# A change to a kernel

A Trainium2 kernel in raw Bass. Each change is traced through the code before it is run; then its result is given, and at the end why.

## The inputs

From the reference program:

~~~python
D_MODEL = 1024
BATCH = 1
SEQ = 512
DEPTH = 2
N_A_LAYERS = DEPTH // 2
N_B_LAYERS = DEPTH - N_A_LAYERS
EXPAND = 2
D_A = EXPAND * D_MODEL
POOL_WINDOWS = (2, 4, 8, 16)
N_POOL_GROUPS = len(POOL_WINDOWS)
POOL_GW = D_A // N_POOL_GROUPS
ATTN_PAIRS = ((128, 1), (512, 4), (2048, 16))
N_GROUPS = len(ATTN_PAIRS)
N_HEADS = 16
HEAD_DIM = D_MODEL // N_HEADS
D_B = N_HEADS * HEAD_DIM
BLK = 128
DN_ALPHA = (2 * DEPTH) ** 0.25
DN_BETA = (8 * DEPTH) ** -0.25
LN_EPS = 1e-5
NEG_INF = -1e30
DEPTH_2 = 1
MIX_W = 1024
CONV_K = 3
CONV_GROUPS = 8
HEAD_DIM_2 = 64
N_KV = 4
HPG = N_HEADS // N_KV
KV_W = N_KV * HEAD_DIM_2
L_CMP = 32
STRIDE_CMP = 16
CMP_HIDDEN = 128
L_SEL = 64
N_SEL_BLOCKS = 16
WINDOW = 512
Q_BLOCK = 16
CHUNK = 128
GM_GROUPS = 8
GM_GW = MIX_W // GM_GROUPS
N_BRANCH = 3
EPS = 1e-6
NEG = -1e30
A_OFF = 0
A_COLS = 4 * MIX_W
B_OFF = A_OFF + A_COLS
B_COLS = 2 * MIX_W + 6 * KV_W + 3 * N_HEADS
C_OFF = B_OFF + B_COLS
C_COLS = 3 * MIX_W
G_OFF = C_OFF + C_COLS
def setup_inputs(seed=0):
    out = dict(first_inputs(seed))
    for name, value in second_inputs(seed + 1).items():
        if name != "x":
            out[name + "_2"] = value
    for name, value in third_inputs(seed + 2).items():
        if name != "x":
            out[name + "_3"] = value
    return out
def setup_inputs(seed=0):
    import zlib
    import numpy as np
    out = dict(_drawn_inputs(seed))
    spreads = {}
    factors = {'norm2_w_3': 3.184}
    for name, (base, spread) in spreads.items():
        noise = np.random.default_rng([zlib.crc32(name.encode()), seed]).standard_normal(out[name].shape)
        drawn = base * np.exp(spread * noise) if base else spread * noise
        out[name] = __import__('jax').numpy.asarray(drawn.astype(out[name].dtype))
    for name, factor in factors.items():
        out[name] = (out[name] * factor).astype(out[name].dtype)
    return out
~~~

## The kernel

This version passes the check below. Parts that the changes do not touch are left out, as marked.

~~~python
import math
import numpy as np
import concourse.bass as bass
from concourse import mybir
from contextlib import ExitStack
F32 = mybir.dt.float32
F32R = mybir.dt.float32r
ACT = mybir.ActivationFunctionType
ALU = mybir.AluOpType
AX = mybir.AxisListType
P = 128
S = 512
D = 1024
KT = D // P
# ... lines 15 to 61 left out
def hybrid_jobs():
# ... lines 63 to 71 left out
    early = early_gates()
    post = [(n, m) for n in ("g1", "br0", "br1", "gv", "u", "gz", "g2", "br2", "o")
            for m in range(KT) if (n, m) not in early]
# ... lines 75 to 95 left out
def build(nc, d, out_t):
# ... lines 97 to 99 left out
    with ctx:
# ... lines 101 to 114 left out
        def sem(name):
            phase_sems.append(nc.alloc_semaphore(name=name))
            return phase_sems[-1]
# ... lines 118 to 133 left out
        psum = ctx.enter_context(nc.psum_tensor("psum", [P, 8, S], F32))
# ... lines 135 to 199 left out
        def keep_low(pool, t, j, hi, hi_in, lo_in):
            pool.wait_ge(hi_in, j + 1)
            nc.gpsimd.tensor_tensor(lo_part(t), ring[:, t % RING * 1024:(t % RING + 1) * 1024],
                                    hi[j % len(hi)].bitcast(F32), ALU.subtract)
            pool.drain().then_inc(lo_in, 1)
        def keep_store(sp, t, j, hi, lo_in, kept, to):
            sp.wait_ge(lo_in, j + 1)
            sp.dma_start(half_store[to, 0], hi[j % len(hi)].bitcast(F32)).then_inc(kept, 16)
            sp.dma_start(half_store[to, 1], lo_part(t).bitcast(F32)).then_inc(kept, 16)
        def halve_tiles(pool, t0, n):
            for t in range(t0, t0 + n):
                i = split_no[t]
                src = ring[:, t % RING * 1024:(t % RING + 1) * 1024]
                pool.wait_ge(w_in[t % RING], 16 * (t // RING + 1))
                if i - NHI in split_tiles:
                    pool.wait_ge(w_used, split_tiles[i - NHI] + 1)
                if t == 0:
                    nc.gpsimd.tensor_scalar(hi_part(t)[:, 0:256], src[:, 0:256], 1.0, 1.0, ALU.mult, ALU.mult)
                    pool.drain()
                    nc.gpsimd.tensor_tensor(lo_part(t)[:, 0:256], src[:, 0:256], hi_part(t)[:, 0:256].bitcast(F32),
                                            ALU.subtract)
                    pool.drain().then_inc(first_part, 1)
                    nc.gpsimd.tensor_scalar(hi_part(t)[:, 256:], src[:, 256:], 1.0, 1.0, ALU.mult, ALU.mult)
                    pool.drain()
                    nc.gpsimd.tensor_tensor(lo_part(t)[:, 256:], src[:, 256:], hi_part(t)[:, 256:].bitcast(F32),
                                            ALU.subtract)
                    pool.drain().then_inc(w_split, 1)
                    continue
                nc.gpsimd.tensor_scalar(hi_part(t), src, 1.0, 1.0, ALU.mult, ALU.mult)
                pool.drain()
                nc.gpsimd.tensor_tensor(lo_part(t), src, hi_part(t).bitcast(F32), ALU.subtract)
                pool.drain().then_inc(w_split, 1)
        def parts_of(t, width=P):
            return (w.rearrange("p (b m) -> p b m", m=width) for w in (hi_part(t), lo_part(t)))
        def three(out, w_hi, w_lo, a_hi, a_lo, start, stop):
            nc.tensor.matmul(out, w_hi, a_hi, start=start, stop=False)
            nc.tensor.matmul(out, w_hi, a_lo, start=False, stop=False)
            return nc.tensor.matmul(out, w_lo, a_hi, start=False, stop=stop)
        def tile_columns(pe, t, bank, hi, lo, k0=0, n_k=KT, lo_sem=None, kept=None, midway=None,
                         ks=range(KT)):
            pe.wait_ge(w_split, split_no[t] + 1)
            w_hi, w_lo = parts_of(t)
            if k0 + ks[0] == 0:
                bank_take(pe, bank)
            for k in ks:
                if lo_sem is not None:
                    pe.wait_ge(lo_sem, k0 + k + 1)
                if kept is not None and k == KT - 1:
                    pe.wait_ge(*kept)
                last = three(psum[:, bank], w_hi[:, k], w_lo[:, k], hi[k0 + k], lo[k0 + k],
                             k0 + k == 0, k0 + k == n_k - 1)
                if midway is not None and k == ks[0] + 1:
                    midway()
            if ks[-1] == KT - 1:
                last.then_inc(w_used, 1 if kept is None else 2)
        def tiles_together(pe, jobs, hi, lo, lo_sem):
            parts = []
            for t, bank in jobs:
                pe.wait_ge(w_split, split_no[t] + 1)
                bank_take(pe, bank)
                parts.append((bank, *parts_of(t)))
            for k in range(KT):
                pe.wait_ge(lo_sem, k + 1)
                for i, (bank, w_hi, w_lo) in enumerate(parts):
                    last = three(psum[:, bank], w_hi[:, k], w_lo[:, k], hi[k], lo[k], k == 0, k == KT - 1)
                    if k == KT - 1:
                        last.then_inc(w_used, 1)
        def singles(t0, n):
            return [as_r(t0 + i, 1) for i in range(n)]
        mod2 = small[:, 16:40]
        a_col, g_col = small[:, 40:48], small[:, 48:56]
        mod3 = small[:, 88:184].rearrange("p (m i) -> p m i", i=2)
        row_used, row_last = [0] * ROW_SLOTS, [0] * ROW_SLOTS
        b_ada = par[:, PCOL["b_ada"]:PCOL["b_ada"] + 24]
        def residual_norm(block, w0, per_out, a_hi, a_lo, a_sem, resid, z, h, h_hi, h_lo, sq0, scale_of,
                          bias_of, name, begun=0, square_next=None, before_finish=None):
            SUMMED = KT - 1 if square_next is None else KT - 2
            st = tiles(sq0 + 2, 2)
            sq = [tiles(t, 1)[:, 0] for t in (50, 51, 52, 53, sq0, sq0 + 1)]
            sq_sum, shift_sq = (tiles(t, 1)[:, 0] for t in (54, 55))
            HELD = 4
            n_w = 1 + KT - begun if begun else KT * per_out
            rest_done, held_in, late_in = sem(name + "rest_done"), sem(name + "held"), sem(name + "late")
            sq_added, sq_total = sem(name + "sq_added"), sem(name + "sq_total")
            centre_in, shift_in, shift_sq_in = sem(name + "centre"), sem(name + "shift"), sem(name + "shift_sq")
# ... lines 285 to 290 stand in the diff
            def out_bank(m):
                return 6 if begun and m == begun else m % 4
            def tiles_used(m):
                return w0 + (1 + max(0, m + 1 - begun) if begun else (m + 1) * per_out)
            @block.sync
            def _(sp):
                load_tiles(sp, w0 + RING, n_w)
            @block.gpsimd
            def _(pool):
                halve_tiles(pool, w0, n_w)
                for k in range(1, SUMMED):
                    pool.wait_ge(squared, k + 1)
# ... lines 303 to 312 stand in the diff
                    bank_take(pe, 4)
                    pe.wait_ge(held_in, 1)
                    nc.tensor.matmul(psum[:, 4], mean_d, st[:, 1], start=True, stop=True).then_inc(centre_in, 1)
                AHEAD = 3
                for m in range(KT):
                    midway = held_mean if m == KT - 2 else None
                    if m < begun:
                        if m == 0:
                            pe.wait_ge(a_sem, AHEAD)
                            tile_columns(pe, w0 + 1, out_bank(begun), a_hi, a_lo, ks=range(AHEAD))
                            pe.wait_ge(w_split, split_no[w0] + 1)
                            pe.wait_ge(a_sem, KT)
                        w_hi, w_lo = parts_of(w0)
                        bank_take(pe, m % 4)
                        three(psum[:, m % 4], w_hi[:, m], w_lo[:, m], a_hi[KT - 1], a_lo[KT - 1], True,
                              True).then_inc(rest_done if m < begun - 1 else w_used, 1)
                    elif begun:
                        tile_columns(pe, w0 + 1 + m - begun, out_bank(m), a_hi, a_lo, midway=midway,
                                     ks=range(AHEAD if m == begun else 0, KT))
                    else:
                        for part in range(per_out):
                            tile_columns(pe, w0 + m * per_out + part, m % 4, a_hi, a_lo, part * KT,
                                         per_out * KT, a_sem if m == 0 else None,
                                         midway=midway if part == 0 else None)
                bank_take(pe, 7)
                pe.wait_ge(late_in, 1)
                nc.tensor.matmul(psum[:, 7], mean_d, st[:, 1], start=True, stop=False)
                pe.wait_ge(centred, KT)
                nc.tensor.matmul(psum[:, 7], mean_d, z[:, KT - 1], start=False, stop=True).then_inc(shift_in, 1)
                bank_take(pe, 5)
                for k in range(SUMMED, KT - 1):
                    pe.wait_ge(squared, k + 1)
                    nc.tensor.matmul(psum[:, 5], mean_d, sq[k % 6], start=(k == SUMMED), stop=False)
                pe.wait_ge(sq_total, 1)
                nc.tensor.matmul(psum[:, 5], mean_d, sq_sum, start=(SUMMED == KT - 1), stop=False)
                pe.wait_ge(squared, KT)
                nc.tensor.matmul(psum[:, 5], mean_d, sq[(KT - 1) % 6], start=False, stop=True).then_inc(power_in, 1)
                stay_busy(pe, 6, 5 if square_next is None else 4)
            @block.vector
            def _(dve):
                def finish(m):
                    if before_finish is not None:
                        before_finish(dve, m)
                    if begun and m < begun - 1:
                        dve.wait_ge(rest_done, m + 1)
                    else:
                        dve.wait_ge(w_used, tiles_used(m))
                    if m < begun:
                        nc.vector.tensor_tensor(z[:, m], z[:, m], psum[:, m % 4], ALU.add).then_inc(bk_free[m % 4], 1)
                    else:
                        nc.vector.scalar_tensor_tensor(z[:, m], resid[:, m], ALPHA, psum[:, out_bank(m)],
                                                       ALU.mult, ALU.add).then_inc(bk_free[out_bank(m)], 1)
                def centre(k):
                    nc.vector.scalar_tensor_tensor(z[:, k], psum[:, 4], -KT / HELD, z[:, k], ALU.mult,
                                                   ALU.add).then_inc(centred, 1)
                def unshift(k):
                    nc.vector.tensor_tensor(z[:, k], z[:, k], psum[:, 7], ALU.subtract)
                def scale(k):
                    nc.vector.scalar_tensor_tensor(z[:, k], z[:, k], scale_of(k), psum[:, 5], ALU.mult,
                                                   ALU.mult).then_inc(scaled_k, 1)
                def low(k):
                    if h_lo is None:
                        return
                    dve.wait_ge(h_hi_in, k + 1)
                    nc.vector.scalar_tensor_tensor(h_lo[k], z[:, k], bias_of(k), h_hi[k].bitcast(F32),
                                                   ALU.add, ALU.subtract).then_inc(h_lo_in, 1)
                finish(0)
                for m in range(1, HELD):
                    finish(m)
                    dve.drain()
                    nc.vector.tensor_tensor(st[:, 1], st[:, 1] if m > 1 else z[:, 0], z[:, m], ALU.add)
                dve.drain().then_inc(held_in, 1)
                for m in range(HELD, KT - 2):
                    finish(m)
                dve.drain()
                dve.wait_ge(centre_in, 1)
                for k in range(KT - 2):
                    centre(k)
                finish(KT - 2)
                dve.drain()
                centre(KT - 2)
                nc.vector.tensor_tensor(st[:, 1], z[:, HELD], z[:, HELD + 1], ALU.add)
                nc.vector.scalar_tensor_tensor(z[:, KT - 1], psum[:, 4], -KT / (HELD * ALPHA), resid[:, KT - 1],
                                               ALU.mult, ALU.add).then_inc(bk_free[4], 1)
                dve.drain()
                nc.vector.tensor_tensor(st[:, 1], st[:, 1], z[:, KT - 2], ALU.add).then_inc(late_in, 1)
                dve.wait_ge(w_used, tiles_used(KT - 1))
                nc.vector.scalar_tensor_tensor(z[:, KT - 1], z[:, KT - 1], ALPHA, psum[:, (KT - 1) % 4],
                                               ALU.mult, ALU.add).then_inc(centred, 1)
                dve.drain().then_inc(bk_free[(KT - 1) % 4], 1)
# ... lines 403 to 413 stand in the diff
                dve.wait_ge(rooted_s, 1)
# ... lines 415 to 424 stand in the diff
                low(KT - 1)
                dve.sem_inc(bk_free[5], 1)
            @block.scalar
            def _(act):
                def shifted(k):
                    nc.scalar.activation(h[:, k], z[:, k], ACT.Identity, bias=bias_of(k)).then_inc(h_late_in, 1)
                nc.scalar.preload_act_table_set(LN_EXP)
                for k in range(KT):
                    act.wait_ge(centred, k + 1)
                    if k >= 6:
                        act.wait_ge(sq_added, k - 5)
# ... lines 436 to 441 stand in the diff
                nc.scalar.activation(psum[:, 5], st[:, 0], ACT.Exp, scale=-0.5).then_inc(rooted_s, 1)
                if square_next is None:
                    for k in range(KT):
                        act.wait_ge(scaled_k, k + 1)
                        nc.scalar.activation(h_hi[k], z[:, k], ACT.Identity, bias=bias_of(k)).then_inc(h_hi_in, 1)
                        nc.scalar.activation(h[:, k], z[:, k], ACT.Identity, bias=bias_of(k))
                else:
                    for k in range(KT):
                        act.wait_ge(scaled_k, k + 1)
                        square_next(act, k, z[:, k], bias_of(k))
                    last_shifts.append((h_in, h_late_in, shifted))
            return h_lo_in if square_next is None else last_shifts[0]
        row_in_s, row_read = [], []
        def row_fetch(eng, j, s, at):
            if row_used[s]:
                eng.wait_ge(row_read[0], row_last[s])
            eng.dma_start(arena[:, at * S:at * S + 1024], d["mod_rows"][j]).then_inc(row_in_s[s], 16)
            row_used[s] += 1
            row_last[s] = j + 1
        def row_dot(dve, j, s, use, at, junk, i, vec):
            dve.wait_ge(row_in_s[s], 16 * use)
            return nc.vector.scalar_tensor_tensor(arena[:, junk * S:junk * S + 1024],
                                                  arena[:, at * S:at * S + 1024], 1.0, vec, ALU.mult, ALU.mult,
                                                  accum_out=mod3[:, j, i:i + 1] if j < ROWS_MOD else
                                                  mod2[:, j - ROWS_MOD:j - ROWS_MOD + 1])
        def first_block(block):
            x_in = tiles(0, KT)
            x_hi, x_lo = singles(8, 8), singles(16, 8)
            pl = tiles(40, 16)
            p_hi, p_lo = singles(24, 16), singles(40, 16)
            sg = tiles(60, 16)
            g_hi, g_lo = singles(8, 16), singles(60, 16)
            PADS = 16
            WID = PADS + S
            ubuf = [arena[:, 56 * S + b * WID:56 * S + (b + 1) * WID] for b in range(2)]
            sbuf = [arena[:, 56 * S + 2 * WID:56 * S + 3 * WID], arena[:, 76 * S:76 * S + WID]]
            NEAR = 2 * P
            dist0 = arena[:, 76 * S:76 * S + NEAR + 3]
            dist12 = arena[:, 76 * S + S + 4:76 * S + S + 260]
            ubuf_ones = arena[:, 40 * S:41 * S]
            x_got = [sem(f"x_got{k}") for k in range(KT)]
            con_got, par_got = sem("con_got"), sem("par_got")
            x_hi_in, x_lo_in = sem("x_hi_in"), sem("x_lo_in")
            u_in, u_free, pads = sem("u_in"), sem("u_free"), sem("pads")
            p_raw, p_hi_in, p_lo_in = sem("p_raw"), sem("p_hi_in"), sem("p_lo_in")
            grp_half, g_raw, g_hi_in, g_lo_in = sem("grp_half"), sem("g_raw"), sem("g_hi_in"), sem("g_lo_in")
            dist_in = sem("dist_in")
            C0, W0, V0, Q0 = 32, 40, 56, 80
            O0 = Q0 + 56 + KEPT_FIRST
            keeps = first_keeps()
            keep_hi = [as_r(74, 2)]
            keep_hi_in, keep_lo_in, kept_in = sem("f_keep_hi"), sem("f_keep_lo"), sem("f_kept")
            def keeps_to(f):
                return sum(k <= f for k in keeps)
            def q_at(p, i):
                return Q0 + 7 * p + i + (keeps_to(7 * (p - 1) + i) if p else 0)
            def keep_at(j):
                p, i = divmod(keeps[j], 7)
                return q_at(p + 1, i) - 1
            row_in_s.extend(sem(f"row_in{s}") for s in range(ROW_SLOTS))
            row_read.append(sem("row_read"))
            cb_in, cb_ready, cr_in, cr_ready = sem("cb_in"), sem("cb_ready"), sem("cr_in"), sem("cr_ready")
            cb = arena[:, 56 * S:60 * S]
            c3_row, c2_row = arena[:, 60 * S:62 * S], arena[:, 62 * S:64 * S]
            row_at_1, junk_1 = (40, 42, 44, 46, 32, 34, 36), 38
            row_at_2 = (64, 66, 68, 70, 72)
            LATE_SLOTS = len(row_at_2)
            to_split(0, Q0)
            for p in range(KT):
                for i in range(7):
                    to_split(q_at(p, i), 1)
            to_split(O0, 9 + 2)
            @block.sync
            def _(sp):
                load_tiles(sp, 0, 1)
                for k in range(KT):
                    sp.dma_start(x_in[:, k], d["x_t"][k * P:(k + 1) * P]).then_inc(x_got[k], 16)
                load_tiles(sp, 1, RING - 1)
                sp.dma_start(con[:], d["con"]).then_inc(con_got, 16)
                sp.dma_start(par[:], d["par"]).then_inc(par_got, 16)
                load_tiles(sp, RING, C0)
            @block.gpsimd
            def _(pool):
                halve_tiles(pool, 0, C0)
# ... lines 526 to 564 left out
            def _(dve):
# ... lines 566 to 570 left out
                for k in range(KT):
                    dve.wait_ge(x_hi_in, k + 1)
                    nc.vector.tensor_tensor(x_lo[k], x_in[:, k], x_hi[k].bitcast(F32),
                                            ALU.subtract).then_inc(x_lo_in, 1)
                def low(o):
                    dve.wait_ge(p_hi_in, o + 1)
                    nc.vector.tensor_tensor(p_lo[o], pl[:, o], p_hi[o].bitcast(F32),
                                            ALU.subtract).then_inc(p_lo_in, 1)
                dve.wait_ge(con_got, 16)
                for o in range(16):
# ... lines 581 to 592 left out
                    nc.vector.scalar_tensor_tensor(pl[:, o], src[:, PADS:], 1.0 / WINDOWS[g],
                                                   u[:, PADS:], ALU.mult,
                                                   ALU.subtract).then_inc(u_free, 1)
# ... lines 596 to 607 left out
            def _(pool):
                halve_tiles(pool, C0, 8)
# ... lines 610 to 644 left out
            def _(dve):
                def low(o):
                    dve.wait_ge(g_hi_in, o + 1)
                    nc.vector.tensor_tensor(g_lo[o], sg[:, o], g_hi[o].bitcast(F32),
                                            ALU.subtract).then_inc(g_lo_in, 1)
# ... lines 650 to 703 left out
            def _(pool):
                halve_tiles(pool, V0, 24)
# ... lines 706 to 828 left out
            def _(pool):
                for p in range(PAIRS):
                    for i in range(7):
# ... lines 832 to 834 left out
                        halve_tiles(pool, q_at(p, i), 1)
                halve_tiles(pool, O0, EARLY)
            @block.tensor
            def _(pe):
# ... lines 839 to 878 left out
                for n in range(NU):
# ... lines 880 to 889 left out
                    if filler(n) is not None:
# ... lines 891 to 920 left out
            def _(dve):
# ... lines 922 to 950 left out
                def low(p):
                    dve.wait_ge(o_hi_in, p + 1)
                    nc.vector.tensor_tensor(o_lo[p], gated[:, p], o_hi[p].bitcast(F32),
                                            ALU.subtract).then_inc(o_lo_in, 1)
# ... lines 955 to 979 left out
            def _(act):
# ... lines 981 to 992 left out
                for n in range(NU):
# ... lines 994 to 1009 left out
                    if filler(n) is not None:
# ... lines 1011 to 1023 left out
            def pre_square(act, k, src, bias):
                if k >= 4:
                    act.wait_ge(pre_summed, k - 3)
                nc.scalar.activation(pre_sq[:, k % 4], src, ACT.Square, bias=bias).then_inc(pre_squared, 1)
# ... lines 1028 to 1032 left out
        def hybrid_block(block, squared, summed_k, x_in, x_late_in, shifted):
# ... lines 1034 to 1059 left out
            sq, st = tiles(64, 4), tiles(68, 2)
# ... lines 1061 to 1094 left out
            def _(sp):
# ... lines 1096 to 1099 left out
                sp.wait_ge(squared, KT)
# ... lines 1101 to 1109 left out
            def _(pool):
                for job in (pre + slots)[2:] + post[0:NHI]:
                    halve_tiles(pool, at[job], 1)
            @block.tensor
            def _(pe):
                bank_take(pe, 4)
                for k in range(KT):
                    pe.wait_ge(squared, k + 1)
# ... lines 1118 to 1168 left out
            def _(act):
                act.wait_ge(summed_k, KT)
                nc.scalar.activation(st[:, 0], psum[:, 4], ACT.Ln, bias=ccol("eps"))
                act.drain()
                nc.scalar.activation(psum[:, 4], st[:, 0], ACT.Exp, scale=-0.5).then_inc(rooted_s, 1)
# ... lines 1174 to 1229 left out
            def _(dve):
                dve.wait_ge(rooted_s, 1)
                def low(k):
                    dve.wait_ge(h_hi_in, k + 1)
                    nc.vector.scalar_tensor_tensor(h_lo[k], h[:, k], mod2[:, k:k + 1], h_hi[k].bitcast(F32),
                                                   ALU.add, ALU.subtract).then_inc(h_lo_in, 1)
# ... lines 1236 to 1244 left out
                nc.vector.tensor_tensor(wgl_lo, wgl, wgl_hi.bitcast(F32), ALU.subtract).then_inc(wgl_lo_in, 1)
# ... lines 1246 to 1638 left out
            def _(pool):
                for job in with_kept[NHI:]:
# ... lines 1641 to 1648 left out
                    halve_tiles(pool, at[job], 1)
                halve_tiles(pool, CT0, N_CT)
# ... lines 1651 to 1659 left out
            def _(act):
# ... lines 1661 to 1672 left out
                def take(job):
# ... lines 1674 to 1679 left out
                    if kind in ("br0", "br1", "br2"):
# ... lines 1681 to 1685 left out
                        if kind == "br2":
# ... lines 1687 to 1692 left out
                            if m == KT - 1:
# ... lines 1694 to 1696 left out
                                for k in range(KT):
                                    nc.scalar.activation(sqc[:, k], ctx_h[:, k], ACT.Square).then_inc(c_sq, 1)
# ... lines 1699 to 1747 left out
                    else:
# ... lines 1749 to 1751 left out
                        nc.scalar.activation(sqo[:, m % 2], psum[:, b], ACT.Square).then_inc(bk_free[b], 1)
# ... lines 1753 to 1782 left out
                for k in range(KT):
# ... lines 1784 to 1792 left out
                    nc.scalar.activation(square, x[:, k], ACT.Square).then_inc(x_sq, 1)
# ... lines 1794 to 1809 left out
            def _(dve):
                def cut_low(lo, src, hi, hi_sem, lo_sem):
                    for k in range(KT):
                        dve.wait_ge(hi_sem, k + 1)
                        nc.vector.tensor_tensor(lo[k], src[:, k], hi[k].bitcast(F32),
                                                ALU.subtract).then_inc(lo_sem, 1)
# ... lines 1816 to 1843 left out
                for j in range(4):
                    nc.vector.scalar_tensor_tensor(vt[:, j], vt[:, j], stats[:, 48 + 2 * j:49 + 2 * j],
                                                   ln_bc[:, 0:D], ALU.subtract, ALU.mult)
# ... lines 1847 to 1853 left out
                def low_g(m):
                    dve.wait_ge(yg_hi_in, m + 1)
                    nc.vector.tensor_tensor(yg_lo[m], yg[:, m], yg_hi[m].bitcast(F32),
                                            ALU.subtract).then_inc(yg_lo_in, 1)
# ... lines 1858 to 1873 left out
                def low_m(m):
                    dve.wait_ge(mg_hi_in, m + 1)
                    nc.vector.tensor_tensor(mg_lo[m], mg[:, m], mg_hi[m].bitcast(F32),
                                            ALU.subtract).then_inc(mg_lo_in, 1)
# ... lines 1878 to 1903 left out
                def low_ctx(k):
                    dve.wait_ge(c_hi_in, k + 1)
                    nc.vector.tensor_tensor(ctx_lo[k], ctx_h[:, k], ctx_hi[k].bitcast(F32),
                                            ALU.subtract).then_inc(c_lo_in, 1)
# ... lines 1908 to 1935 left out
                def low_n(k):
                    dve.wait_ge(n_hi_in, k + 1)
                    nc.vector.tensor_tensor(n_lo[k], hn[:, k], n_hi[k].bitcast(F32), ALU.subtract).then_inc(n_lo_in, 1)
# ... lines 1939 to 1952 left out
        def recurrent_heads(block, hn, n_lo_in, kept_in):
# ... lines 1954 to 1977 left out
            def _(pool):
                halve_tiles(pool, T0, H0 - T0)
# ... lines 1980 to 2137 left out
            st = [arena[:, 71 * S + 768 + t * 384:71 * S + 768 + (t + 1) * 384].rearrange("p (c n) -> p c n", n=P)
# ... lines 2139 to 2167 left out
            def outputs(pe, hd):
# ... lines 2169 to 2172 left out
                for c in range(4):
                    fwd = st[0][:, c - 1] if c else seed[0][:, hd]
                    bwd = st[1][:, c] if c < 3 else seed[1][:, hd]
# ... lines 2176 to 2188 left out
            def squares(act, hd):
# ... lines 2190 to 2192 left out
                nc.scalar.activation(o_r, psum[:, 6], ACT.Square).then_inc(sq_done, 1)
# ... lines 2194 to 2452 left out
            def _(dve):
# ... lines 2454 to 2461 left out
                def sums(hd):
# ... lines 2463 to 2474 left out
                    for t, op in ((0, ALU.subtract), (1, ALU.add)):
# ... lines 2476 to 2482 left out
                def diff(s):
# ... lines 2484 to 2495 left out
                    nc.vector.tensor_tensor(k_lo, ref_f, f_key, ALU.subtract)
                    nc.vector.tensor_tensor(q_hi, f[:, :, 1], ref_f, ALU.subtract)
                    nc.vector.tensor_tensor(q_lo, ref_b, b[:, :, 0], ALU.subtract)
                    nc.vector.tensor_tensor(k_hi, b_key, ref_b, ALU.subtract).then_inc(diff_done, 1)
# ... lines 2500 to 2524 left out
                def states(hd, t):
# ... lines 2526 to 2528 left out
                    for c in range(3):
# ... lines 2530 to 2532 left out
                        else:
                            src = st[t][:, at + 1 if t else at - 1]
                        end = e_end[:, 4 + at + 1:4 + at + 2] if t else e_end[:, at:at + 1]
                        last = nc.vector.scalar_tensor_tensor(st[t][:, at], src, end, psum[:, 4 + t, chunk(at)],
# ... lines 2537 to 2590 left out
        def recurrent_tail(block, mod, a2, head_done, out_done, b_in, y_hi_in, sig_b0, outputs, mean_square, squares,
# ... lines 2592 to 2638 left out
            mean_done, squared = sem("t_mean_done"), sem("t_squared")
# ... lines 2640 to 2664 left out
            def _(pool):
# ... lines 2666 to 2680 left out
                def add_square(k):
                    pool.wait_ge(squared, k + 1)
# ... lines 2683 to 2685 left out
                for i in range(KEPT_TAIL, len(order)):
                    halve_tiles(pool, at[order[i]], 1)
# ... lines 2688 to 2696 left out
                halve_tiles(pool, B0, END - B0)
            @block.tensor
            def _(pe):
# ... lines 2700 to 2731 left out
                pe.wait_ge(squared, KT)
# ... lines 2733 to 2737 left out
            def _(act):
# ... lines 2739 to 2759 left out
                def square(k):
# ... lines 2761 to 2763 left out
                    nc.scalar.activation(sq[:, k % 2], cv[:, k], ACT.Square).then_inc(squared, 1)
# ... lines 2765 to 2790 left out
                nc.scalar.activation(sq[:, 0], psum[:, 6], ACT.Square).then_inc(squared, 1)
# ... lines 2792 to 2811 left out
            def _(dve):
                def low(k):
                    dve.wait_ge(y_hi_in, k + 1)
                    nc.vector.tensor_tensor(y_lo[k], yg[:, k], y_hi[k].bitcast(F32),
                                            ALU.subtract).then_inc(y_lo_in, 1)
# ... lines 2817 to 2876 left out
                def unshift(k):
                    nc.vector.tensor_tensor(cv[:, k], cv[:, k], psum[:, 6], ALU.subtract)
                def low_c(k):
                    dve.wait_ge(c_hi_in, k + 1)
                    nc.vector.tensor_tensor(c_lo[k], psum[:, (2, 5)[k % 2]], y_hi[k].bitcast(F32),
                                            ALU.subtract).then_inc(c_lo_in, 1)
                dve.wait_ge(squared, KT + 1)
                unshift(0)
                dve.wait_ge(power_in, 1)
                nc.vector.tensor_tensor(psum[:, 7], psum[:, 7], sq[:, 0], ALU.subtract).then_inc(var_in, 1)
# ... lines 2887 to 2925 left out
            def _(dve):
                def low(m):
                    dve.wait_ge(mg_hi_in, m + 1)
                    nc.vector.tensor_tensor(m_lo[m], mg[:, m], m_hi[m].bitcast(F32),
                                            ALU.subtract).then_inc(mg_lo_in, 1)
# ... lines 2931 to 2954 left out
                def low2(k):
                    dve.wait_ge(h_hi_in, k + 1)
                    nc.vector.scalar_tensor_tensor(h_lo[k], h2[:, k], mod[:, 24 + k, 0:1], h_hi[k].bitcast(F32),
                                                   ALU.add, ALU.subtract).then_inc(h_lo_in, 1)
# ... lines 2959 to 2967 left out
            def _(act):
# ... lines 2969 to 2975 left out
                for m in range(KT):
# ... lines 2977 to 2979 left out
                    nc.scalar.activation(sq2[:, m % 2] if m else st2[:, 1], x[:, m], ACT.Square).then_inc(sq_done, 1)
# ... lines 2981 to 3036 left out
            def _(dve):
# ... lines 3038 to 3059 left out
                def low(f):
                    dve.wait_ge(gt_hi_in, f + 1)
                    nc.vector.tensor_tensor(t_lo[f], gt[:, f], t_hi[f].bitcast(F32),
                                            ALU.subtract).then_inc(gt_lo_in, 1)
# ... lines 3064 to 3113 left out
            def _(act):
# ... lines 3115 to 3117 left out
                for m in range(KT):
# ... lines 3119 to 3121 left out
                    nc.scalar.activation(sq3[:, m % 2] if m else st3[:, 1], x[:, m], ACT.Square).then_inc(o_sq, 1)
# ... lines 3123 to 3313 left out
~~~

## The check

Each version is built for the chip and then run in the instruction-level simulator with its race detector on. The run must end, and the outputs must be finite and agree with the reference within bounds. A version can fail by a data race, a semaphore race, a deadlock, NaN or inf, wrong values, a read of memory that it has not written, or a refusal by the build. The simulator fills memory that was never written with NaN and refuses most reads of bytes that still belong to an earlier tile.

## Change 1, to the kernel above

~~~diff
--- before.py
+++ after.py
@@ -285,6 +285,8 @@
             power_in, var_in = sem(name + "power"), sem(name + "var")
             centred, squared = sem(name + "centred"), sem(name + "squared")
             rooted_s, scaled_k = sem(name + "rooted"), sem(name + "scaled")
+            shift_kept, late_shifted = sem(name + "shift_kept"), sem(name + "late_shifted")
+            LATE = KT if square_next is None else KT - 3
             h_hi_in, h_lo_in = sem(name + "h_hi"), sem(name + "h_lo")
             h_in, h_late_in = sem(name + "h"), sem(name + "h_late")
             last_shifts = []
@@ -303,10 +305,15 @@
                     nc.gpsimd.tensor_tensor(sq_sum, sq[0] if k == 1 else sq_sum, sq[k % 6], ALU.add)
                     pool.drain().then_inc(sq_added if k < SUMMED - 1 else sq_total, 1)
                 if square_next is not None:
-                    halve_tiles(pool, w0 + n_w, 2)
+                    pool.wait_ge(squared, KT)
+                    pool.wait_ge(shift_kept, 1)
+                    for k in range(LATE, KT):
+                        nc.gpsimd.tensor_tensor(z[:, k], z[:, k], st[:, 1], ALU.subtract).then_inc(late_shifted, 1)
+                    halve_tiles(pool, w0 + n_w, 1)
                     for k in range(5):
                         pool.wait_ge(scaled_k, k + 1)
                         nc.gpsimd.tensor_scalar(h[:, k], z[:, k], bias_of(k), None, ALU.add).then_inc(h_in, 1)
+                    halve_tiles(pool, w0 + n_w + 1, 1)
             @block.tensor
             def _(pe):
                 def held_mean():
@@ -403,11 +410,12 @@
                 dve.wait_ge(squared, KT)
                 dve.wait_ge(shift_sq_in, 1)
                 early = 1 if square_next is None else 2
+                middle = 2 if square_next is None else 3
                 for k in range(early):
                     unshift(k)
                 dve.wait_ge(power_in, 1)
                 nc.vector.tensor_tensor(psum[:, 5], psum[:, 5], shift_sq, ALU.subtract).then_inc(var_in, 1)
-                ahead = early + 2
+                ahead = early + middle
                 for k in range(early, ahead):
                     unshift(k)
                 dve.drain()
@@ -415,10 +423,14 @@
                 for k in range(KT):
                     if k == ahead:
                         dve.drain()
-                    if k == KT - ahead:
+                    if k == LATE - ahead:
+                        if LATE < KT:
+                            dve.wait_ge(shift_kept, 1)
                         dve.drain().then_inc(bk_free[7], 1)
+                    if k >= LATE:
+                        dve.wait_ge(late_shifted, k - LATE + 1)
                     scale(k)
-                    if k + ahead < KT:
+                    if k + ahead < LATE:
                         unshift(k + ahead)
                     if k >= 1:
                         low(k - 1)
@@ -436,6 +448,8 @@
                     nc.scalar.activation(sq[k % 6], z[:, k], ACT.Square).then_inc(squared, 1)
                 act.wait_ge(shift_in, 1)
                 nc.scalar.activation(shift_sq, psum[:, 7], ACT.Square).then_inc(shift_sq_in, 1)
+                if square_next is not None:
+                    nc.scalar.activation(st[:, 1], psum[:, 7], ACT.Copy).then_inc(shift_kept, 1)
                 act.wait_ge(var_in, 1)
                 nc.scalar.activation(st[:, 0], psum[:, 5], ACT.Ln, bias=ccol("eps_ln"))
                 act.drain()
~~~

### Trace

1. Hunks in order.
   - Names: semaphores `shift_kept` and `late_shifted`, and `LATE` = 8 when `square_next` is None, otherwise 5.
   - GpSimd: new waits on `squared` and `shift_kept`, three subtractions `z[:, k] -= st[:, 1]`, and the two `halve_tiles` calls placed around the `h` loop.
   - VectorE before the loop: `middle`, so `ahead` = early + middle.
   - VectorE loop: the position of the `bk_free[7]` release, a wait on `shift_kept`, waits on `late_shifted`, and the unshift bound.
   - ScalarE: a Copy of `psum[:, 7]` into `st[:, 1]`, incrementing `shift_kept`.

2. Does the None variant change? There `early` = 2, `middle` = 2 and `ahead` = 4, as before. `LATE - ahead` = 4 equals the old `KT - ahead`. `if LATE < KT` is false, `k >= LATE` never holds, and both the GpSimd and ScalarE additions are guarded by `square_next is not None`. The instruction stream is the same, apart from two unused semaphores. The allocator's room for them is on omitted lines, so no count can be formed.

3. VectorE loop with `square_next` set: `early` = 1, `middle` = 3, `ahead` = 4, `LATE` = 5.
   - Before the loop: unshift(0), the variance subtraction, unshift(1), (2), (3), then `dve.drain()`.
   - k=0: scale(0), then unshift(4), since 4 < 5.
   - k=1: 1 == LATE - ahead, so it waits for `shift_kept`, drains and frees bank 7. Then scale(1), with no unshift because 5 < 5 is false.
   - k=2 and 3: scale only.
   - k=4: drain, then scale(4), whose unshift finished by the drain at k=1.
   - k=5, 6, 7: waits for `late_shifted` at 1, 2, 3, then scale.
   Every column 0..4 is unshifted once by VectorE and 5..7 once by GpSimd (`range(LATE, KT)`). The arithmetic is complete.

4. Is `z[:, 5..7]` safe to rewrite on GpSimd? Its writers on VectorE signal `centred`; the last write of column 7 carries `.then_inc(centred, 1)`. ScalarE waits `centred` at k+1 before each Square, and GpSimd waits `squared` at KT. TensorE reads `z[:, KT - 1]` in the matmul that increments `shift_in`; ScalarE waits `shift_in` before the Copy that raises `shift_kept`. The ScalarE and TensorE readers are therefore done before GpSimd starts. The three subtractions touch different columns, so no GpSimd core reads another's preceding output.

5. Is `st[:, 1]` free when ScalarE writes it? VectorE's last write raises `late_in`, TensorE waits for that, reads `st[:, 1]` into bank 7, and its later matmul raises `shift_in`. MATMULs complete in program order, so `shift_in` covers both. The held matmul is earlier still. The write is ordered, and GpSimd's read follows `shift_kept`. Other aliases of that tile may be on omitted lines.

6. Operand legality. The Copy reads PSUM and writes SBUF on ScalarE. GpSimd reads `z` and `st` from the arena only, which respects the rule of the Trainium skill's PSUM page that GpSimd cannot touch PSUM; that explains why the SBUF copy exists.

7. Could the new waits close a cycle? GpSimd waits for `squared` = 8 only after finishing its sum loop, so `sq_added` and `sq_total` are already given. `shift_kept` needs `shift_in`, which needs `late_in` and `centred`, none dependent on this later GpSimd work. VectorE at k=1 needs `shift_kept`, which ScalarE issues before its wait on `var_in`. `late_shifted` 1..3 comes before GpSimd's `scaled_k` waits. Those go to 5, supplied by scale(0)..scale(4), which need nothing from `late_shifted`. The first halving between them waits on a load and on `w_used` of an older tile, as before. The second halving now waits for scale(4), and nothing printed in this block consumes it. No cycle appears.

8. Is bank 7 released too soon? Its readers are the ScalarE Square, the ScalarE Copy, and unshift(0)..(4). The release follows the `shift_kept` wait and a drain after unshift(4). TensorE cannot reclaim the bank early.

9. Do two engines touch bank 7 at once before that release? ScalarE runs
   `nc.scalar.activation(shift_sq, psum[:, 7], ACT.Square).then_inc(shift_sq_in, 1)`
   followed directly by
   `nc.scalar.activation(st[:, 1], psum[:, 7], ACT.Copy).then_inc(shift_kept, 1)`.
   VectorE runs `dve.wait_ge(shift_sq_in, 1)` and then `unshift(0)`, which is `tensor_tensor(z[:, k], z[:, k], psum[:, 7], ALU.subtract)`. Previously the Square was ScalarE's only read of bank 7, and this wait put every VectorE read after it. Now the Copy is issued after the instruction whose increment lets VectorE go.

10. Does anything else order the Copy against unshift(0)? VectorE's first `shift_kept` wait is at k=1, after unshift(0)..(4). ScalarE has no wait between Square and Copy, and its next, `var_in`, comes after the Copy. VectorE's other waits before unshift(0) are `squared` and `shift_sq_in`, both met before the Copy completes. The pair is unordered in both directions.

11. Do reads count? Both access all 128 partitions and all 512 columns of one 2 KiB bank. The Trainium skill's PSUM page says that ScalarE and VectorE on the same bank and quadrant at one time raise a collision, reads against reads included, with wrong data for the readers. unshift(0) becomes ready on completion of the Square and the Copy follows the Square on ScalarE with no wait between, so overlap is likely: unshift(0) streams 512 elements at 0.96 GHz while Copy streams 512 at 1.2 GHz. unshift(1)..(3) are separated from it only by `power_in`, which does not depend on the Copy either.

12. Bank 5 for comparison: VectorE's variance subtraction raises `var_in` before ScalarE's Ln reads it, and `rooted_s` gates scale. That handover stays exclusive; only bank 7 lost its exclusion.

13. Weighing: values, counts, column coverage and progress all hold. The one fault found is the ScalarE Copy of bank 7 unordered with VectorE's unshift(0), met whenever `square_next` is given. As plain memory the pair is only two reads, so the remaining doubt is whether the check reports a read-read bank conflict. The forecast is a PSUM bank conflict on bank 7.

Verdict before the run: it fails with a data race (chance of passing: 35 in 100).

### Result

The version failed with a data race.

~~~text
PsumBankConflict: PSUM bank conflict (core 0): DVE READ(psum) and the earlier Activation READ(psum) both use PSUM bank 7, partitions 0-31, and nothing orders them: the earlier instruction is Activation instruction #567 and engine DVE is only synchronized with Activation instructions through #566.
Prior Instruction I-9640 : ACT Activation out=[dt.float32@arena_set+30208:[[43008, 128], [1, 512]]] in=[dt.float32@psum_set+3584:[[4096, 128], [1, 512]], 0, 1, 0] func=ActivationFunctionType.Copy  update:S[l2_shift_kept]++1
Current Instruction I-9593 : DVE TensorTensor wait:S[l2_shift_sq]>=1 out=[dt.float32@arena_set+12288:[[43008, 128], [1, 512]]] in=[dt.float32@arena_set+12288:[[43008, 128], [1, 512]], dt.float32@psum_set+3584:[[4096, 128], [1, 512]]] op=AluOpType.subtract 
~~~

## Trying a fix

Step 9 found it: Activation instruction #567 is the Copy that updates `l2_shift_kept`, while DVE's TensorTensor waits only on `l2_shift_sq`, reached through #566, the Square. A repair must put `shift_kept` before `unshift(0)`; the printed wait at k=1 comes too late, so it moves up.

~~~diff
--- before.py
+++ after.py
@@ -410,4 +410,6 @@
                 dve.wait_ge(squared, KT)
                 dve.wait_ge(shift_sq_in, 1)
+                if LATE < KT:
+                    dve.wait_ge(shift_kept, 1)
                 early = 1 if square_next is None else 2
                 middle = 2 if square_next is None else 3
@@ -425,6 +427,4 @@
                         dve.drain()
                     if k == LATE - ahead:
-                        if LATE < KT:
-                            dve.wait_ge(shift_kept, 1)
                         dve.drain().then_inc(bk_free[7], 1)
                     if k >= LATE:
~~~

Every VectorE read of bank 7 now follows both ScalarE reads, and the release of the bank still follows them. The Copy needs only `shift_in` and free space in `st[:, 1]`, neither supplied by VectorE after the moved wait, so no cycle forms. No semaphore total changes. What remains is a hidden second fault: later users of the `st[:, 1]` bytes on left-out lines, or the order of the two halvings. That risk is moderate to small. Chance of passing: 85 in 100.

The patched version passed the check.

The run confirms that `shift_kept` before `unshift(0)` clears the conflict; the patched version was not run on a chip. The patch cures the fault and gives up only the overlap of the Copy with VectorE's first unshifts. Two claims are wrong: "the printed wait at k=1" stood at k=0, as `LATE - ahead` is 5 - 5, and "must" is too strong, since issuing the Copy before the Square would let `shift_sq_in` cover both.

## Why change 1 failed

The Trainium skill's PSUM page gives the deciding rule: two engines that use one PSUM bank and quadrant at the same time collide, even when both only read.

Before the change, the Square was ScalarE's only read of this value in bank 7, so `shift_sq_in` protected every unshift.

A chip would be harmed if the reads overlap: the page reports `PSUM_COLLISION` and wrong data for colliding readers. Whether they overlap in this kernel was not tried on a chip.

The trace in hindsight. Steps 9 and 10 decided it, with the right pair.

Step 2 is false: "`early` = 2, `middle` = 2 and `ahead` = 4" and "`LATE - ahead` = 4". Without `square_next` they are 1, 2, 3, and the difference is 5, equal to the old `KT - ahead`.

Step 3 is false: "`early` = 1, `middle` = 3, `ahead` = 4". The values are 2, 3, 5; unshift(0) to (4) all precede the loop, the release is at k=0, and the later drain is at k=5. "unshift(4), since 4 < 5" in the loop never happens.

Steps 7 and 10 repeat "k=1" for the `shift_kept` wait; it is k=0. Step 11's "unshift(1)..(3)" after `power_in` should be (2) to (4).

The result settles step 13's doubt: the check does report two reads. Steps 2 and 5 left allocator room and aliases to omitted lines; the patched version passed with both as they stand.

To carry over. When a second read of a PSUM bank is added behind an instruction whose semaphore hands the bank to another engine, check that each of the other engine's accesses to that bank and quadrant is ordered against the new read, before it or after it, since two reads there at the same time also collide.
